# A change to a kernel

A Trainium2 kernel in raw Bass. Each change is traced through the code before it is run; then its result is given, and at the end why.

## The inputs

From the reference program:

~~~python
D_MODEL = 1024
BATCH = 1
SEQ = 512
DEPTH = 1
DEC_BATCH = 8
DEC_SEQ = 8
PAST_LEN = 4096
PAGE_SIZE = 128
BRANCH_W = 512
CHUNK = 128
GM_GROUPS = 8
GM_HD = BRANCH_W // GM_GROUPS
RW_HEADS = 8
RW_HD = BRANCH_W // RW_HEADS
RW_W_LORA = 64
RW_A_LORA = 64
RW_G_LORA = 128
RW_COLS = 3 * BRANCH_W + RW_W_LORA + RW_A_LORA + RW_G_LORA
XA_HEADS = 4
XA_HD = BRANCH_W // XA_HEADS
N_MEM = 256
N_BRANCH = 3
IN_COLS = 2 * BRANCH_W + RW_COLS + BRANCH_W + N_BRANCH * D_MODEL
IN_SPLITS = (BRANCH_W, 2 * BRANCH_W, 2 * BRANCH_W + RW_COLS, 3 * BRANCH_W + RW_COLS)
RW_SPLITS = (BRANCH_W, 2 * BRANCH_W, 3 * BRANCH_W, 3 * BRANCH_W + RW_W_LORA,
             3 * BRANCH_W + RW_W_LORA + RW_A_LORA)
N_GROUPS = 4
EXP_PER_GROUP = 8
EXP_TOPK = 2
EXP_FF = 512
RMS_EPS = 1e-6
LN_EPS = 1e-5
GN_EPS = 64e-5
kernel_name = "hybrid_gmlp_rwkv7_memxattn_hiermoe_step"
~~~

The reference program's inputs, by name, type and shape:

~~~text
x_prompt: float32 [1, 512, 1024]
x_sample: float32 [8, 8, 1024]
state_rwkv_S: float32 [1, 8, 8, 64, 64]
state_rwkv_shift: float32 [1, 8, 1792]
cache_mem_k: float32 [1, 8, 256, 4, 128]
cache_mem_v: float32 [1, 8, 256, 4, 128]
mem_prompt: float32 [1, 256, 1024]
norm1_g: float32 [1, 1024]
w_in: float32 [1, 1024, 6400]
gate_b: float32 [1, 3072]
gm_ln_g: float32 [1, 512]
gm_ln_b: float32 [1, 512]
gm_ws: float32 [1, 8, 128, 128]
gm_bs: float32 [1, 8, 128]
rw_mu: float32 [1, 1792]
rw_w0: float32 [1, 512]
rw_w2: float32 [1, 64, 512]
rw_a0: float32 [1, 512]
rw_a2: float32 [1, 64, 512]
rw_g2: float32 [1, 128, 512]
rw_k_k: float32 [1, 512]
rw_k_a: float32 [1, 512]
rw_r_k: float32 [1, 8, 64]
rw_lnx_g: float32 [1, 512]
rw_lnx_b: float32 [1, 512]
xa_wk: float32 [1, 1024, 512]
xa_wv: float32 [1, 1024, 512]
w_branch: float32 [1, 3, 512, 1024]
w_out: float32 [1, 1024, 1024]
norm2_g: float32 [1, 1024]
rg_w: float32 [1, 1024, 4]
rg_b: float32 [1, 4]
re_w: float32 [1, 4, 1024, 8]
re_b: float32 [1, 4, 8]
e_wg: float32 [1, 4, 8, 1024, 512]
e_wu: float32 [1, 4, 8, 1024, 512]
e_wd: float32 [1, 4, 8, 512, 1024]
final_g: float32 [1024]
~~~

## The kernel

This version passes the check below. Parts that the changes do not touch are left out, as marked.

~~~python
from contextlib import ExitStack
import concourse.bass as bass
import concourse.mybir as mybir
import numpy as np
from concourse.alu_op_type import AluOpType as ALU
ACT = mybir.ActivationFunctionType
AX = mybir.AxisListType
F32 = mybir.dt.float32
F32R = mybir.dt.float32r
I32 = mybir.dt.int32
U32 = mybir.dt.uint32
D = 1024
KD = D // 128
SEQ = 512
DB, DS = 8, 8
NS = DB * DS
NT = SEQ + NS
W = 512
NB = W // 128
TILES = [(128 * t, 128) for t in range(SEQ // 128)] + [(SEQ, NS)]
# ... lines 21 to 32 left out
CAP = 64
# ... lines 34 to 45 left out
class Steps:
    def __init__(self, sem, names, ahead=0):
        self.sem, self.names, self.at, self.ahead = sem, list(names), {}, ahead
        self.next = 0
        for n, name in enumerate(self.names):
            assert name not in self.at, name
            self.at[name] = n + 1
    def done(self, instruction, name):
        assert self.names[self.next % len(self.names)] == name, (self.names[self.next % len(self.names)], name)
        self.next += 1
        instruction.then_inc(self.sem, 1)
    def wait(self, engine, name, i=0):
        value = i * len(self.names) + (self.ahead * len(self.names) + self.at[name])
        if isinstance(i, int):
            engine.wait_ge(self.sem, value)
        else:
            await_round(engine, self.sem, value)
    def before(self, engine, name, i):
        await_round(engine, self.sem, i * len(self.names) + ((self.ahead - 1) * len(self.names) + self.at[name]))
class Sequence:
    def __init__(self, engine, sem):
        self.engine, self.sem, self.base, self.n = engine, sem, 0, 0
# ... lines 68 to 80 left out
    def add(kind, src, width, parts, tiles=KD):
# ... lines 82 to 103 left out
def build(nc, x_prompt, x_sample, state_rwkv_S, state_rwkv_shift, cache_mem_k, cache_mem_v, mem_prompt,
# ... lines 105 to 110 left out
    with ctx:
# ... lines 112 to 122 left out
        def sem(name):
            return ctx.enter_context(nc.semaphore(name))
        banks8 = ctx.enter_context(nc.psum_tensor("bank", [128, 8, 512], F32))
        psum = [banks8[:, b, :] for b in range(8)]
        def pair(u, m):
            return banks8[:, 4 * (u % 2) + 2 * m:4 * (u % 2) + 2 * m + 2, :]
# ... lines 129 to 140 left out
        before = sb("before", [128, 128])
# ... lines 142 to 192 left out
        sq = [sb(f"sq{b}", [128, NT], F32, z + 2304 * b) for b in range(NB)]
# ... lines 194 to 263 left out
        iota_i = sb("iota_i", [128, CAP], I32, z + 25344)
        iota_f = sb("iota_f", [128, CAP], F32, z + 25600)
        far = sb("far", [128, SPAN * CAP * EX // 128], I32, z + 25856)
        cu = z
        def route_tile(name, shape, dtype=F32):
            nonlocal cu
            n = 4
            for s in shape[1:]:
                n *= s
            t = sb(name, shape, dtype, cu)
            cu += (n + 31) // 32 * 32
            return t
# ... lines 276 to 281 left out
        mi = [route_tile(f"mi{n}", [128, 5, 8], U32) for n in range(3)]
# ... lines 283 to 286 left out
        eid = route_tile("eid", [128, 2, 5])
        oh12 = route_tile("oh12", [128, 2, 5, EX])
        sel = route_tile("sel", [128, 6, EX])
        post = route_tile("post", [128, 2, 5, EX])
        slot12 = route_tile("slot12", [128, 2, 5])
        row_f = route_tile("row_f", [128, 2, 2, 5])
        row_i = route_tile("row_i", [128, 2, 2, 5], I32)
        place1 = route_tile("place1", [128, 2 * 5, CAP])
        row1 = route_tile("row1", [128, 2 * 5, 2, EX])
        empty = route_tile("empty", [128, 2 * EX])
# ... lines 297 to 299 left out
        sg = sb("sg", [CAP, FF], F32, z3 + 45056)
        h2 = sb("h2", [CAP, FF], F32, z3 + 47104)
        ht = [sb(f"ht{n}", [128, 4, CAP], F32, z3 + 49152 + 1024 * n) for n in range(2)]
# ... lines 303 to 306 left out
        wcol = route_tile("wcol", [128, 2 * 5, CAP])
        late = route_tile("late", [128, 2, 2 * 5])
# ... lines 309 to 320 left out
        addr = route_tile("addr", [128, 2, 5], U32)
# ... lines 322 to 326 left out
        ig = route_tile("ig", [128, 1], U32)
        is_ = route_tile("is_", [128, 1], U32)
# ... lines 329 to 335 left out
        y_d = nc.dram_tensor("expert_outputs", (2 * NT, D), F32, kind="Internal").ap()
        xn2_rows = xn2_d.rearrange("t (a d) -> (t a) d", a=2)
        y_rows = y_d.rearrange("t (a d) -> (t a) d", a=2)
        tab_d = nc.dram_tensor("token_lists", (SPAN * CAP * EX, 1), I32, kind="Internal").ap()
# ... lines 340 to 344 left out
        first_unit = {k: kinds.index(k) for k in kinds}
# ... lines 346 to 355 left out
        Steps.constant = consts_ready
# ... lines 357 to 369 left out
        act_n1 = Steps(sem("act_n1"), ["table", ("sq", 0), ("root", 0), ("sq", 1), ("root", 1)] + both("hi", 0)
                       + [("sq", 2), ("root", 2)] + both("hi", 1) + [("sq", 3), ("root", 3)] + both("hi", 2) + [("sq", 4), ("root", 4)]
                       + both("hi", 3) + both("hi", 4) + ["par", "bs"])
        dve_n1 = Steps(sem("dve_n1"), ["clear", ("xn", 0), ("xn", 1)] + both("lo", 0) + [("xn", 2)] + both("lo", 1) + [("xn", 3)] + both("lo", 2)
# ... lines 374 to 385 left out
        dve_r = Steps(sem("dve_r"), ["prev"] + [("mixed", b) for b in MIX[0:6]] + [("sum", b) for b in range(NB)] + ["floor", "norm"]
# ... lines 387 to 409 left out
        STATE = FIRST + [x for c in range(1, NC) for x in [("x", c), ("u", c), ("y", c), ("s", c)]]
        pe_st = Steps(sem("pe_st"), [("s0", b) for b in range(NB)] + STATE + ["sfin"])
        act_st = Steps(sem("act_st"), [("s0", b) for b in range(NB)] + [x for x in STATE if x[0] != "s"] + ["sfin"])
# ... lines 413 to 416 left out
        act_gn = Steps(sem("act_gn"), [("sq", 0), ("root", 0), ("affine", 0), ("sq", 1, 0), ("sq", 1, 1), "xsm", ("root", 1),
                                       ("affine", 1, 0), ("affine", 1, 1)])
        dve_gn = Steps(sem("dve_gn"), [("centre", 0), ("bv", 0), ("var", 0), ("inverse", 0), ("unit", 0), ("add", 0), ("o", 0),
# ... lines 420 to 423 left out
        act_g = Steps(sem("act_g"), ["w0", "w1", "ws", "root"] + [("o", t) for t in range(5)])
# ... lines 425 to 447 left out
        scattered = [sem("scattered0"), sem("scattered1")]
        yb_loaded = [[sem(f"yb{t}_{k}_loaded") for k in range(2)] for t in range(5)]
# ... lines 450 to 452 left out
        pe_o = Steps(sem("pe_o"), [(x[0], c, *x[1:]) for c in range(OUTS) for x in
                                   [("part", 0), ("part", 1), ("part", 2)] + ROWS_STEPS[0] + [("part", 3)] + sum(ROWS_STEPS[1:], [])])
        act_o = Steps(sem("act_o"), [(w, c, t) for c in range(OUTS) for w, t in
                                     [("sq", 0), ("sq", 1), ("ht", 0), ("sq", 2), ("ht", 1), ("sq", 3), ("ht", 2), ("ht", 3),
                                      ("sq", 4), ("ht", 4)]])
# ... lines 458 to 461 left out
        act_t = Steps(sem("act_t"), ["root"] + [("x2", t) for t in range(5)] + ["exp_g", "exp_e", "weights"])
        dve_t = Steps(sem("dve_t"), ["clear", "sumsq", "ms", "rstd", "lg", "dg", "sel", "places", "rows", "lists", "addr", "de", "c12", "weights"])
# ... lines 464 to 467 left out
                                   + ([("d", e - 1)] if e else []) + ([("ht", e)] if e < EX else [])])
        act_e = Steps(sem("act_e"), [("silu", e) for e in range(EX)])
        dve_e = Steps(sem("dve_e"), [x for e in range(EX + 1) for x in ([("xs", 0)] if e == 0 else [])
                                     + ([("xs", e + 1)] if e + 1 < EX else []) + ([("h", e)] if e < EX else []) + ([("y", e - 1)] if e else [])
                                     + ([("ht", e)] if e < EX else [])])
        act_f = Steps(sem("act_f"), [("scaled", t) for t in range(4)] + [("sq", 0), ("root", 0), ("scaled", 4)]
                      + [x for t in range(1, 5) for x in (("sq", t), ("root", t))])
        dve_f = Steps(sem("dve_f"), ["clear"] + [("pair", t) for t in range(4)] + [("sum", 0), ("pair", 4)]
                      + [x for t in range(1, 5) for x in (("sum", t), ("inverse", t - 1), ("y", t - 1))]
                      + [("inverse", 4), ("y", 4)])
        wgu = [w[0].rearrange("g e (k p c) f -> (g e) p k (c f)", k=2, c=4) for w in (e_wg, e_wu)]
        wdn = e_wd[0].rearrange("g e (k p c) d -> (g e) p k (c d)", k=2, c=2)
        def moe_sp(sp):
            def load(e, n, halves=(0, 1)):
# ... lines 482 to 486 left out
            sp.dma_start(fgb[:, :], final_g.rearrange("(a d) -> a d", a=1).to_broadcast([128, D])).then_inc(fg_loaded, 16)
# ... lines 488 to 510 left out
            for n in range(2):
                sp.wait_ge(scattered[n], 16 * (EX // 2 - 1))
            sp.wait_ge(cleared, 32)
            general_sp(sp)
            for t, (t0, tn) in enumerate(TILES):
# ... lines 516 to 518 left out
            for t in range(4):
                dve_f.wait(sp, ("y", t))
                sp.dma_start(y_prompt[0, 128 * t:128 * t + 128, :], h[:, t, :]).then_inc(stored, 16)
            dve_f.wait(sp, ("y", 4))
            sp.dma_start(y_sample.rearrange("b t d -> (b t) d"), h[0:NS, 4, :]).then_inc(stored, 16)
            sp.wait_ge(stored, 16 * (6 + NB + 5))
        def idle_products(pe, bank, n):
            for _ in range(n):
# ... lines 527 to 558 left out
        def out_act(act, c):
# ... lines 560 to 562 left out
            def square(t):
                tn = TILES[t][1]
                dve_o.wait(act, ("h", c, t))
                if t or c:
                    act_o.wait(act, ("sq", c, t - 1) if t else ("sq", c - 1, 4))
# ... lines 568 to 588 left out
        def out_dve(dve, c):
# ... lines 590 to 601 left out
            else:
                dve.memset(lg8[:, :, :], -1e30)
                dve_t.done(dve.memset(sel[:, :, :], 0.0), "clear")
                act_o.wait(dve, ("sq", c, 4))
# ... lines 606 to 612 left out
        def moe_pe(pe):
# ... lines 614 to 704 left out
            for t in range(5):
# ... lines 706 to 708 left out
                if t == 4:
                    dve_f.wait(pe, ("sum", 0))
# ... lines 711 to 714 left out
        def moe_act(act, seq):
            dve_t.wait(act, "ms")
            act_t.done(act.activation(rstd[:, 0:5], ssq[:, 0:5], ACT.Sqrt), "root")
            dve_t.wait(act, "rstd")
            dve_o.wait(act, ("h", OUTS - 1, 4))
            for t, (t0, tn) in enumerate(TILES):
                act_t.done(act.activation(x2[0:tn, t, :], h[0:tn, t, :], ACT.Identity, scale=rstd[0:tn, t:t + 1]), ("x2", t))
            for t, (t0, tn) in enumerate(TILES):
# ... lines 723 to 738 left out
            act.activation(rstd[:, 5:6], ones[:, 0:1], ACT.Sqrt)
            def scaled(t):
                tn = TILES[t][1]
                act.wait_ge(yb_loaded[t][0], 16)
                act_f.done(act.activation(yb[t][0:tn, 0:D], yb[t][0:tn, 0:D], ACT.Identity, scale=c12[0:tn, 0, t:t + 1]), ("scaled", t))
            for t in range(4):
                scaled(t)
            for t, (_, tn) in enumerate(TILES):
                if t == 1:
                    scaled(4)
                dve_f.wait(act, ("sum", t))
                if t >= 1:
                    act_f.wait(act, ("sq", t - 1))
                act_f.done(act.activation(sqx[0:tn, :], h[0:tn, t, :], ACT.Square, accum_out=ssq[0:tn, t:t + 1]), ("sq", t))
                act_f.wait(act, ("sq", t))
                act_f.done(act.activation(rstd[0:tn, t:t + 1], ssq[0:tn, t:t + 1], ACT.Sqrt, bias=rstd[0:tn, 6:7], scale=1.0 / D),
                           ("root", t))
        def moe_dve(dve, seq):
            act_t.wait(dve, "root")
# ... lines 758 to 762 left out
            def wide(ap, n):
                return ap.unsqueeze(2).to_broadcast([128, 5, n])
            def iota5(n):
                return iota_f[:, 0:n].unsqueeze(1).to_broadcast([128, 5, n])
# ... lines 767 to 769 left out
            seq(dve.tensor_tensor(lg[:, :, :], lg[:, :, :], rb[:, :].unsqueeze(1).to_broadcast([128, 5, n36]), ALU.add))
            dve_t.done(dve.tensor_copy(lg8[:, :, 0:NG], lg[:, :, 0:NG]), "lg")
            dve_t.wait(dve, "lg")
            def top(src, n):
# ... lines 774 to 776 left out
                for t in range(5):
                    last = dve.max_index(mi[n][:, t, :], mx[n][:, t, :], src[:, t, :])
                seq(last)
                seq(dve.tensor_copy(ix[:, n, :], mi[n][:, :, 0]))
# ... lines 781 to 783 left out
            seq(dve.tensor_tensor(les4[:, :, :, :], lg[:, :, NG:n36].rearrange("p t (g e) -> p t g e", e=NE),
                                  ohg[:, :, :].unsqueeze(3).to_broadcast([128, 5, NG, NE]), ALU.mult))
# ... lines 786 to 790 left out
            for k in range(2):
                last = dve.scalar_tensor_tensor(eid[:, k, :], ix[:, 0, :], float(NE), ix[:, 1 + k, :], ALU.mult, ALU.add)
# ... lines 793 to 796 left out
            dve.tensor_tensor(sel[:, 0:4, :], oh12[:, 0, 0:4, :], oh12[:, 1, 0:4, :], ALU.add)
            dve_t.done(dve.tensor_tensor(sel[0:NS, 4, :], oh12[0:NS, 0, 4, :], oh12[0:NS, 1, 4, :], ALU.add), "sel")
            flat12 = oh12[:, :, :, :].rearrange("p k t e -> p (k t) e")
            for n in range(2):
                dve.tensor_tensor(row1[:, :, n, :], flat12,
                                  row_f[:, n, :, :].rearrange("p k t -> p (k t)").unsqueeze(2).to_broadcast([128, 10, EX]), ALU.mult)
            pe_t.wait(dve, "pos")
            seq(dve.tensor_tensor(post[:, :, :, :], oh12[:, :, :, :],
                                  psum[5][:, 0:5 * EX].rearrange("p (t e) -> p t e", e=EX).unsqueeze(1).to_broadcast([128, 2, 5, EX]),
                                  ALU.mult))
            dve_t.done(dve.tensor_reduce(slot12[:, :, :], post[:, :, :, :], AX.X, ALU.add), "places")
            dve_t.wait(dve, "places")
            dve_t.done(dve.tensor_tensor(place1[:, :, :], iota_f[:, :].unsqueeze(1).to_broadcast([128, 10, CAP]),
                                         slot12[:, :, :].rearrange("p k t -> p (k t)").unsqueeze(2).to_broadcast([128, 10, CAP]),
                                         ALU.is_equal), "rows")
            dve.tensor_copy(cnt[:, :], psum[5][:, 5 * EX:6 * EX])
            seq(dve.scalar_tensor_tensor(eid[:, :, :], slot12[:, :, :], float(EX), eid[:, :, :], ALU.mult, ALU.add))
            pe_t.wait(dve, "lists")
            seq(dve.tensor_scalar(empty[:, :], psum[6][:, 0:2 * EX], 0.0, float(NOWHERE), ALU.is_equal, ALU.mult))
# ... lines 816 to 828 left out
            dve_t.done(dve.tensor_tensor(c12[:, 1, :], c12[:, 0, :], pg[:, 3, :], ALU.mult), "c12")
            dve_t.wait(dve, "c12")
            chosen = oh12[:, :, :, EX - 2:EX].rearrange("p k t i -> p i (k t)")
            def for_both(ap):
                return ap.rearrange("p k t -> p (k t)").unsqueeze(1).to_broadcast([128, 2, 10])
            seq(dve.scalar_tensor_tensor(late[:, :, :], for_both(slot12[:, :, :]), 1.0, chosen, ALU.add, ALU.mult))
            seq(dve.scalar_tensor_tensor(late_row[:, :, :], late[:, :, 0:5], -1.0, late[:, :, 5:10], ALU.add, ALU.add))
            seq(dve.tensor_tensor(late[:, :, :], for_both(c12[:, :, :]), chosen, ALU.mult))
            seq(dve.tensor_tensor(late_c[:, :, :], late[:, :, 0:5], late[:, :, 5:10], ALU.add))
            seq(dve.tensor_tensor(wcol[:, :, :], iota_f[:, :].unsqueeze(1).to_broadcast([128, 10, CAP]),
                                  late_row[:, :, :].rearrange("p i t -> p (i t)").unsqueeze(2).to_broadcast([128, 10, CAP]), ALU.is_equal))
            dve_t.done(dve.tensor_tensor(wcol[:, :, :], wcol[:, :, :],
                                         late_c[:, :, :].rearrange("p i t -> p (i t)").unsqueeze(2).to_broadcast([128, 10, CAP]),
                                         ALU.mult), "weights")
            def normed(to):
                return dve.tensor_tensor(to[:, :, :].rearrange("p c (f n) -> p c f n", n=CAP),
                                         psum[2][:, :].rearrange("p (c f n) -> p c f n", c=4, n=CAP),
                                         g2x[:, :, :].rearrange("p f c -> p c f").unsqueeze(3).to_broadcast([128, 4, 2, CAP]), ALU.mult)
# ... lines 847 to 852 left out
            for e in range(EX + 1):
# ... lines 854 to 860 left out
                if e:
                    pe_m.wait(dve, ("d", e - 1))
                    if e >= 3:
                        dve.wait_ge(scattered[(e - 1) % 2], 16 * ((e - 1) // 2))
                    dve_e.done(dve.tensor_copy(yo[(e - 1) % 2][:, :], psum[4 + (e - 1) % 2][:, :]), ("y", e - 1))
                if e < EX:
# ... lines 867 to 869 left out
                    dve_e.done(dve.tensor_copy(ht[e % 2][:, :, :], psum[3][:, 0:256].rearrange("p (f n) -> p f n", n=CAP)), ("ht", e))
            general_dve(dve)
            dve_f.done(dve.memset(rstd[:, 6:7], RMS_EPS), "clear")
            def final(t):
                tn = TILES[t][1]
                act_f.wait(dve, ("root", t))
                dve_f.done(dve.reciprocal(rstd[0:tn, t:t + 1], rstd[0:tn, t:t + 1]), ("inverse", t))
                dve_f.wait(dve, ("inverse", t))
                dve_f.done(dve.scalar_tensor_tensor(h[0:tn, t, :], h[0:tn, t, :], rstd[0:tn, t:t + 1], fgb[0:tn, :],
                                                    ALU.mult, ALU.mult), ("y", t))
            def pair(t):
                tn = TILES[t][1]
                act_f.wait(dve, ("scaled", t))
                dve.wait_ge(yb_loaded[t][1], 16)
                dve_f.done(dve.scalar_tensor_tensor(yb[t][0:tn, 0:D], yb[t][0:tn, D:2 * D], c12[0:tn, 1, t:t + 1], yb[t][0:tn, 0:D],
                                                    ALU.mult, ALU.add), ("pair", t))
            dve.wait_ge(fg_loaded, 16)
            for t in range(4):
                pair(t)
            for t, (_, tn) in enumerate(TILES):
                if t == 1:
                    pair(4)
                dve_f.wait(dve, ("pair", t))
                pe_y.wait(dve, ("mix", t))
                for c in range(2):
                    cols = slice(512 * c, 512 * c + 512)
                    last = dve.tensor_tensor(h[0:tn, t, cols], psum[MIX_BANK[t][c]][0:tn, :], yb[t][0:tn, cols], ALU.add)
                dve_f.done(last, ("sum", t))
# ... lines 898 to 900 left out
        def moe_pool(pool, seq):
            act_m.wait(pool, ("oh", 2))
            dve_m.wait(pool, ("ol", 2))
            pool.iota(iota_i[:, :], [[1, CAP]], base=0, channel_multiplier=0)
# ... lines 905 to 912 left out
            act_o.wait(pool, ("sq", OUTS - 1, 4))
# ... lines 914 to 917 left out
            def gather(e):
                if e >= 2:
                    pe_m.wait(pool, ("t", e - 2))
                pool.indirect_dma_start(xg[e % 2][:, :], None, xn2_rows, bass.IndirectOffsetOnAxis(il[:, 0, e:e + 1].bitcast(U32), 0),
                                        bounds_check=2 * NT - 1, oob_is_err=False).then_inc(gathered[e % 2], 16)
            gather(0)
            for e in (EX - 2, EX - 1):
                pool.indirect_dma_start(y_rows, bass.IndirectOffsetOnAxis(il[:, 1, e:e + 1].bitcast(U32), 0), xg[1][:, :], None,
                                        bounds_check=4 * NT - 1, oob_is_err=False).then_inc(cleared, 16)
# ... lines 927 to 929 left out
            for e in range(EX - 2):
                if e + 3 < EX:
                    gather(e + 3)
                dve_e.wait(pool, ("y", e))
                pool.indirect_dma_start(y_rows, bass.IndirectOffsetOnAxis(il[:, 1, e:e + 1].bitcast(U32), 0), yo[e % 2][:, :], None,
                                        bounds_check=4 * NT - 1, oob_is_err=False).then_inc(scattered[e % 2], 16)
            general_pool(pool, seq)
        more_loaded, more_gathered, more_scattered = sem("more_loaded"), sem("more_gathered"), sem("more_scattered")
        pe_n = Steps(sem("pe_n"), ["t", "gu", "ht", "y"])
        act_n = Steps(sem("act_n"), ["silu", "ht"])
        dve_n = Steps(sem("dve_n"), ["xs", "h", "y"])
        pool_n = Steps(sem("pool_n"), ["index"])
        MORE = SPAN - 1
        def some_overflow(engine):
            return engine.value_load(most_i[0:1, 0:1], min_val=0, max_val=NT) > CAP
        def general_sp(sp):
            with sp.If(some_overflow(sp)):
                pe_m.wait(sp, ("d", EX - 1))
                sp.wait_ge(listed, 160)
                for p in (0, 64):
                    sp.dma_start(tab[p:p + 64, :, :], tab_d.rearrange("(j s e) a -> s j (e a)", j=SPAN, s=CAP)).then_inc(tab_loaded, 16)
# ... lines 951 to 956 left out
        def general_pe(pe):
            with pe.If(some_overflow(pe)):
                with pe.Fori(0, EX) as e:
                    with pe.Fori(0, MORE) as j:
# ... lines 961 to 969 left out
                        for f in range(4):
                            mm = pe.transpose(psum[3][:, CAP * f:CAP * f + CAP], h2[:, 256 * (f // 2) + f % 2:256 * (f // 2) + 256:2], ident[0:CAP, 0:CAP])
# ... lines 972 to 975 left out
        def general_act(act):
            dve_e.wait(act, ("h", EX - 1))
            with act.If(some_overflow(act)):
                with act.Fori(0, EX) as e:
                    with act.Fori(0, MORE) as j:
# ... lines 981 to 984 left out
                        act_n.done(act.activation(ht[0][:, :, :], psum[3][:, 0:256].rearrange("p (f n) -> p f n", n=CAP), ACT.Copy), "ht")
# ... lines 986 to 1006 left out
        def general_pool(pool, seq):
            for n in range(2):
                pool.wait_ge(scattered[n], 16 * (EX // 2 - 1))
            dve_t.wait(pool, "addr")
            pool.wait_ge(far_stored, 16)
            with pool.If(some_overflow(pool)):
# ... lines 1013 to 1017 left out
                with pool.Fori(0, EX) as e:
                    with pool.Fori(0, MORE) as j:
# ... lines 1020 to 1024 left out
                        pool.indirect_dma_start(xg[0][:, :], None, xn2_rows, bass.IndirectOffsetOnAxis(ig[:, 0:1], 0),
                                                bounds_check=2 * NT - 1, oob_is_err=False).then_inc(more_gathered, 16)
                        dve_n.wait(pool, "y", r)
                        pool.indirect_dma_start(y_rows, bass.IndirectOffsetOnAxis(is_[:, 0:1], 0), yg[:, :], None,
                                                bounds_check=4 * NT - 1, oob_is_err=False).then_inc(more_scattered, 16)
# ... lines 1030 to 1032 left out
        def _(sp):
            def load_unit(u):
                kind, _, (what, where), c0, c1, tiles = units[u]
                if u >= 4:
                    sp.wait_ge(unit_used, u - 3)
                slot, width = ring[:, u % 4, :], c1 - c0
                if what == "merge":
                    b, dp = where
                    c = COL_G + b * D + dp * 256 + c0
                    sp.dma_start(slot[:, 0:KD * width].rearrange("p (k n) -> p k n", n=width),
                                 w_in_v[:, :, c:c + width]).then_inc(slot_loaded[u % 4], 16)
                    c = dp * 256 + c0
                    sp.dma_start(slot[:, KD * width:(KD + NB) * width].rearrange("p (k n) -> p k n", n=width),
                                 w_branch[0, b].rearrange("(k p) n -> p k n", p=128)[:, :, c:c + width])\
                        .then_inc(slot_loaded[u % 4], 16)
                    return
                src = {"in": w_in[0], "wk": xa_wk[0], "wv": xa_wv[0], "out": w_out[0]}[what]
                k0 = tiles * (units[u][1] % 2) if kind in WIDE else 0
                sp.dma_start(slot[:, 0:tiles * width].rearrange("p (k n) -> p k n", n=width),
                             src.rearrange("(k p) n -> p k n", p=128)[:, k0:k0 + tiles, where + c0:where + c1])\
                    .then_inc(slot_loaded[u % 4], 16)
            def load_units(*us):
                for u in us:
                    load_unit(u)
            def store(out, in_):
                sp.dma_start(out, in_).then_inc(stored, 16)
            for t in range(4):
                sp.dma_start(x_sb[:, t, :], x_prompt[0, 128 * t:128 * t + 128, :]).then_inc(x_loaded[t], 16)
                if t == 0:
                    sp.dma_start(g1b[:, :], norm1_g.to_broadcast([128, D])).then_inc(g1_loaded, 16)
                elif t == 2:
                    load_units(0)
# ... lines 1065 to 1075 left out
            load_units(1, 2, 3)
# ... lines 1077 to 1079 left out
            load_units(4, 5, 6)
# ... lines 1081 to 1086 left out
            store(shift_sample_out[0], sho[1:9, :])
            for k in range(NB):
                act_st.wait(sp, ("sn", k))
                store(S_sample_out[0, :, 2 * k:2 * k + 2].rearrange("b p i j -> (p i) b j"), sout[:, :, k, :])
            sp.wait_ge(stored, 16 * (2 + NB))
            load_units(7, 8, 9, 10)
            act_st.wait(sp, "sfin")
            store(S_prompt_out[0, 0].rearrange("(k p) i j -> (p i) k j", p=2), sfin[:, :, :])
            dve_gn.wait(sp, ("o", 1, 1))
            sp.wait_ge(stored, 16 * (3 + NB))
            sp.dma_start(wn[:, :, :], gm_ws[0].rearrange("g t s -> t g s")).then_inc(gm_loaded, 16)
            sp.dma_start(lng[:, 0, :], gm_ln_g.to_broadcast([128, W])).then_inc(gm_loaded, 16)
            sp.dma_start(lng[:, 1, :], gm_ln_b.to_broadcast([128, W])).then_inc(gm_loaded, 16)
# ... lines 1100 to 1103 left out
            load_units(11, 12)
            for m in range(2):
                sp.dma_start(mn[:, m, :], mem_prompt[0, 128 * m:128 * m + 128, :]).then_inc(mem_loaded, 16)
            load_units(13, 14)
            dve_g.wait(sp, ("vn", 4))
            store(gmlp_v_out[0].rearrange("b t w -> (b t) w"), vg[0:NS, 4, :])
            load_units(15, 16, 17, 18)
            act_evac.wait(sp, first_unit["wk"] + 1)
            store(mem_k_out[0, 0].rearrange("(m p) h d -> p m (h d)", p=128), kn[:, :, :])
            load_units(19)
# ... lines 1114 to 1121 left out
            load_units(20)
# ... lines 1123 to 1128 left out
            sp.dma_start(rb[:, 0:NG], rg_b.to_broadcast([128, NG])).then_inc(wr_loaded, 16)
            sp.dma_start(rb[:, NG:NG + EX], re_b.rearrange("a g e -> a (g e)").to_broadcast([128, EX])).then_inc(wr_loaded, 16)
# ... lines 1131 to 1152 left out
        def _(pe):
            def unit(u, between=None, parts=(0, 1)):
                kind, n, _, c0, c1, tiles = units[u]
# ... lines 1156 to 1297 left out
            def norms():
                act_r.wait(pe, ("sq", NB - 1))
# ... lines 1300 to 1361 left out
            def scores(it):
# ... lines 1363 to 1367 left out
                elif it == 2:
                    act_st.wait(pe, ("sn", 0))
# ... lines 1370 to 1400 left out
            def turn_vb(c):
# ... lines 1402 to 1409 left out
                if c == 3:
                    act_st.wait(pe, ("sn", 1))
# ... lines 1412 to 1427 left out
            def x_of(c, bank):
                ready(c)
                if c > 0:
                    dve_st.wait(pe, ("s", c - 1))
                    act_st.wait(pe, ("sn", 2) if c == 1 else ("y", c - 1))
# ... lines 1433 to 1467 left out
            def sample_x(bank):
                ready(SMP)
                act_st.wait(pe, ("s0", NB - 1))
# ... lines 1471 to 1491 left out
            def start_turn(b):
                if b >= 2:
                    act_st.wait(pe, ("s0", b - 2))
# ... lines 1495 to 1514 left out
            for it in range(ROUNDS):
# ... lines 1516 to 1518 left out
                for n in range(6):
# ... lines 1520 to 1528 left out
                    if it == 0:
                        if n < NB:
                            start_turn(n)
                        else:
                            for r in (2 * n - 8, 2 * n - 7):
                                if n == NB:
                                    act_st.wait(pe, ("s0", r + 2))
# ... lines 1536 to 1540 left out
                    elif it == 1:
# ... lines 1542 to 1545 left out
                        elif n == 1:
                            act_st.wait(pe, ("x", SMP))
                            sample_turn(6)
                            act_st.wait(pe, ("x", 0))
                            u_of(0, 7, xt)
                        elif n == 2:
                            act_st.wait(pe, ("xturn", SMP))
                            u_of(SMP, 6, xs_t)
                            act_st.wait(pe, ("u", 0))
# ... lines 1555 to 1558 left out
                        elif n == 3:
                            act_st.wait(pe, ("u", SMP))
# ... lines 1561 to 1566 left out
                        else:
                            act_st.wait(pe, ("y", SMP))
                            sample_s(2, 6)
                            act_st.wait(pe, ("y", 0))
                            sample_s(3, 7)
                    else:
                        prev = PAIRS[it - 1]
                        if n // 3 < len(prev):
# ... lines 1575 to 1577 left out
                            elif n % 3 == 1:
                                act_st.wait(pe, ("x", c))
                                if c == 1:
                                    act_st.wait(pe, ("sn", 3))
                                u_of(c, 7, xt)
                            else:
                                act_st.wait(pe, ("u", c))
                                y_of(c, 6)
                                s_of(c, 7)
                    if it == 4:
# ... lines 1588 to 1594 left out
                        elif n == 2:
                            dve_gn.wait(pe, ("bv", 0))
                            act_gn.wait(pe, ("sq", 0))
# ... lines 1598 to 1602 left out
                        elif n == 4:
                            dve_gn.wait(pe, ("inverse", 0))
# ... lines 1605 to 1620 left out
            act_st.wait(pe, ("y", NC - 1))
# ... lines 1622 to 1627 left out
            act_st.wait(pe, "sfin")
            gn1(("mean", 1, 1), 4, mean_heads, lambda b: o_rw[:, b, 256:NT], (3, 2))
            for n in range(2):
                act_gn.wait(pe, ("sq", 1, n))
# ... lines 1632 to 1636 left out
            dve_gn.wait(pe, ("inverse", 1))
# ... lines 1638 to 1796 left out
        def split_plan():
            done = [0]
            def upto(n, split):
                while done[0] < n:
                    split(done[0])
                    done[0] += 1
            return upto
        def unit_raw(u):
            _, _, _, c0, c1, tiles = units[u]
            return ring[:, u % 4, 0:tiles * (c1 - c0)].rearrange("p (k n) -> p k n", n=c1 - c0)
        def unit_high(u):
            _, _, _, c0, c1, tiles = units[u]
            return wh[:, u % 3, 0:tiles * (c1 - c0)].rearrange("p (k n) -> p k n", n=c1 - c0)
        def unit_low(u):
            _, _, _, c0, c1, tiles = units[u]
# ... lines 1812 to 1823 left out
        def _(act):
            seq = Sequence(act, act_seq)
            upto = split_plan()
            def split(u):
# ... lines 1828 to 1831 left out
            dve_n1.wait(act, "clear")
            act_n1.done(act.activation(rstd[:, 6:7], rstd[:, 7:8], ACT.Sqrt), "table")
            def root(t):
# ... lines 1835 to 1837 left out
                act_n1.wait(act, ("sq", t))
# ... lines 1839 to 1880 left out
            for u in range(RWKV_UNITS):
# ... lines 1882 to 1900 left out
                elif u == 2:
# ... lines 1902 to 1906 left out
                    act_r.done(act.activation(nrm[:, :, :], nrm[:, :, :], ACT.Sqrt), "root")
                elif u == 3:
                    pe_r.wait(act, "shift_in")
                    for b in range(NB):
                        dve_r.wait(act, ("sum", b))
# ... lines 1912 to 1935 left out
            def state(dst, bank, name):
                pe_st.wait(act, name)
                act_st.done(act.activation(dst, heads3(psum[bank][:, 0:256]), ACT.Copy), name)
            def y_row(c):
                return o_rw[:, :, C * c:C * c + C]
            def sample_state(b, bank):
                pe_st.wait(act, ("sn", b))
                act_st.done(act.activation(sout[:, :, b, :], heads3(psum[bank][:, :]), ACT.Copy), ("sn", b))
# ... lines 1944 to 1946 left out
            def turned_kt(it):
                pe_turn.wait(act, ("kt", it))
                for a, c in enumerate(PAIRS[it]):
                    last = act.activation(kt[set_of[c]][:, :, :], halves(5)[:, a], ACT.Copy)
                act_turn.done(last, ("kt", it))
            for it in range(ROUNDS):
                pair_ = PAIRS[it] if it < len(PAIRS) else ()
                if it == 4:
                    upto(first_unit["u"] + 1, split)
                for n in range(6):
                    for c in pair_:
                        if n < levels_of[c] - 1:
                            power(c, n)
                    if pair_ and n == 0:
# ... lines 1961 to 1965 left out
                    if it == 0:
                        if n < NB:
                            pe_st.wait(act, ("s0", n))
                            act_st.done(act.activation(s0t[:, n, :, :], heads3(psum[6 + n % 2][:, :]), ACT.Copy), ("s0", n))
# ... lines 1970 to 2002 left out
                    if it == 4:
                        if n == 1:
                            dve_gn.wait(act, ("centre", 0))
                            act_gn.done(act.activation(gsq[0], o_rw[:, :, 0:256], ACT.Square), ("sq", 0))
                        elif n == 2:
                            dve_gn.wait(act, ("var", 0))
                            act_gn.done(act.activation(gnr[0][:, :, :], gnr[0][:, :, :], ACT.Sqrt), ("root", 0))
                        elif n == 4:
                            dve_gn.wait(act, ("unit", 0))
                            for b in range(NB):
                                last = act.activation(o_rw[:, b, 0:256], o_rw[:, b, 0:256], ACT.Identity,
                                                      bias=par[:, P_LB + b:P_LB + b + 1], scale=par[:, P_LG + b:P_LG + b + 1])
                            act_gn.done(last, ("affine", 0))
            pe_st.wait(act, "sfin")
            act_st.done(act.activation(sfin[:, :, :], heads3(psum[6][:, 0:256]), ACT.Copy), "sfin")
            for n in range(2):
                dve_gn.wait(act, ("centre", 1, n))
                act_gn.done(act.activation(gsq[1][:, 2 * n:2 * n + 2, :], o_rw[:, 2 * n:2 * n + 2, 256:NT], ACT.Square), ("sq", 1, n))
# ... lines 2021 to 2023 left out
            act_gn.done(act.activation(gnr[1][:, :, :], gnr[1][:, :, :], ACT.Sqrt), ("root", 1))
# ... lines 2025 to 2030 left out
            for kind, dst in (("u", ug), ("v", vg)):
                u = first_unit[kind] + 1
                upto(u + 3, split)
# ... lines 2034 to 2038 left out
                for t in (0, 4, 1, 2, 3):
                    tn = TILES[t][1]
# ... lines 2041 to 2056 left out
            act_g.done(act.activation(mv[:, :, 1], mv[:, :, 1], ACT.Sqrt), "root")
            for u in range(first_unit["q"], first_unit["q"] + 2):
                upto(u + 3, split)
# ... lines 2060 to 2152 left out
        def _(dve):
            seq = Sequence(dve, dve_seq)
            upto = split_plan()
            def split(u):
# ... lines 2157 to 2162 left out
            def normed(t):
                tn = TILES[t][1]
                act_n1.wait(dve, ("root", t))
# ... lines 2166 to 2247 left out
            for u in range(RWKV_UNITS):
# ... lines 2249 to 2256 left out
                if u == 2:
                    for b in range(NB):
                        act_r.wait(dve, ("z", b))
                        dve_r.done(dve.tensor_tensor_scan(sig[b][:, :], restart[:, :], sig[b][:, :], 0.0, ALU.mult, ALU.add), ("sum", b))
# ... lines 2261 to 2263 left out
                    act_r.wait(dve, "root")
# ... lines 2265 to 2289 left out
            def over_i(ap):
                return ap.unsqueeze(2).to_broadcast([128, NB, C])
            def halves(bank):
                return psum[bank][:, :].rearrange("p (x b n) -> p x b n", x=2, n=C)
            def masks(pair_):
                def m_of(c):
                    return 1 if c == SMP else 0
                def up_of(c):
                    return up[:, m_of(c), :, :].unsqueeze(2).to_broadcast([128, 2, NB, C])
# ... lines 2299 to 2325 left out
            own_ = own[:, :].unsqueeze(2).to_broadcast([128, DB, HD])
            def spread(b):
                act_turn.wait(dve, ("kt", 0))
                dve.tensor_tensor(bsp[:, b, :, :], vb[set_of[SMP]][:, 1, b, :].unsqueeze(1).to_broadcast([128, DB, HD]), own_, ALU.mult)
                dve_st.done(dve.tensor_tensor(ksp[:, b, :, :], kt[set_of[SMP]][:, b, :].unsqueeze(1).to_broadcast([128, DB, HD]),
# ... lines 2331 to 2334 left out
                return ap.rearrange("p (x b) n -> p x b n", b=2)
            def g1_banks(bank, n):
                return banks8[:, bank + 2 * n:bank + 2 * n + 2, 0:320]
            for it in range(ROUNDS):
                pair_ = PAIRS[it] if it < len(PAIRS) else ()
                if it == 4:
                    upto(first_unit["u"] + 1, split)
                masks(pair_)
                if it == 0:
                    mixed(10)
                    mixed(11)
                for n in range(6):
# ... lines 2347 to 2352 left out
                    elif it == 1:
                        if n == 2:
                            state(0, 4)
                        elif n == 3:
                            pe_st.wait(dve, ("y", SMP))
                            act_st.wait(dve, ("s0", NB - 1))
                            for b in range(NB):
                                dve_st.done(dve.tensor_tensor(s0t[:, b, :, :], s0t[:, b, :, :],
                                                              wcs[:, b, :].unsqueeze(2).to_broadcast([128, DB, HD]), ALU.mult), ("scale", b))
# ... lines 2362 to 2366 left out
                    if it == 4:
# ... lines 2368 to 2377 left out
                        elif n == 3:
                            act_gn.wait(dve, ("root", 0))
                            dve_gn.done(dve.reciprocal(gnr[0][:, :, :], gnr[0][:, :, :]), ("inverse", 0))
# ... lines 2381 to 2385 left out
                            dve_gn.done(dve.tensor_tensor(o0, o0, g0_rows(gbv[0]), ALU.add), ("add", 0))
                            pe_gn.wait(dve, ("g", 0))
                            dve_gn.wait(dve, ("add", 0))
                            dve_gn.done(dve.tensor_tensor(o0, o0, g0_banks, ALU.mult), ("o", 0))
                    if it == 5 and n == 1:
                        pe_gn.wait(dve, ("bonus", 1))
                        dve_gn.done(dve.tensor_tensor(gbv[1][:, :, :], banks8[:, 0:4, 0:320], pt[:, 2 * NB:3 * NB, 256:NT], ALU.mult), ("bv", 1))
            o1 = [o_rw[:, 2 * n:2 * n + 2, 256:NT] for n in range(2)]
            for n in range(2):
                pe_gn.wait(dve, ("mean", 1, n))
                dve_gn.done(dve.tensor_tensor(o1[n], o1[n], g1_banks(4, n), ALU.subtract), ("centre", 1, n))
            dve_gn.done(dve.tensor_copy(xsm[:, :, NS:2 * NS], xnl[:, :, SEQ:NT].bitcast(F32)), "xsm")
# ... lines 2398 to 2400 left out
            act_gn.wait(dve, ("root", 1))
            dve_gn.done(dve.reciprocal(gnr[1][:, :, :], gnr[1][:, :, :]), ("inverse", 1))
# ... lines 2403 to 2407 left out
                dve_gn.done(dve.tensor_tensor(o1[n], o1[n], gbv[1][:, 2 * n:2 * n + 2, :], ALU.add), ("add", 1, n))
# ... lines 2409 to 2412 left out
            for kind, dst in (("u", ug), ("v", vg)):
                upto(first_unit[kind] + 4, split)
# ... lines 2415 to 2418 left out
            for t in (0, 4, 1, 2, 3):
                tn = TILES[t][1]
# ... lines 2421 to 2424 left out
            act_g.wait(dve, "root")
            dve.wait_ge(gm_loaded, 16 * (3 + DB))
            seq(dve.reciprocal(mv[:, :, 1], mv[:, :, 1]))
            for t, (_, tn) in enumerate(TILES):
# ... lines 2429 to 2437 left out
            def gated(t):
                tn = TILES[t][1]
# ... lines 2440 to 2546 left out
        def _(pool):
# ... lines 2548 to 2583 left out
                pool_r.done(pool.tensor_copy(ends_p[:, b, :], pt[:, b, SEQ:585:9]), ("last", b))
# ... lines 2585 to 2619 left out
~~~

## The check

Each version is built for the chip and then run in the instruction-level simulator with its race detector on. The run must end, and the outputs must be finite and agree with the reference within bounds. A version can fail by a data race, a semaphore race, a deadlock, NaN or inf, wrong values, a read of memory that it has not written, or a refusal by the build. The simulator fills memory that was never written with NaN and refuses most reads of bytes that still belong to an earlier tile.

## Change 1, to the kernel above

~~~diff
--- before.py
+++ after.py
@@ -932,7 +932,7 @@
                     gather(e + 3)
                 dve_e.wait(pool, ("y", e))
                 pool.indirect_dma_start(y_rows, bass.IndirectOffsetOnAxis(il[:, 1, e:e + 1].bitcast(U32), 0), yo[e % 2][:, :], None,
-                                        bounds_check=4 * NT - 1, oob_is_err=False).then_inc(scattered[e % 2], 16)
+                                        bounds_check=4 * NT - 1, oob_is_err=False, compute_op=ALU.add).then_inc(scattered[e % 2], 16)
             general_pool(pool, seq)
         more_loaded, more_gathered, more_scattered = sem("more_loaded"), sem("more_gathered"), sem("more_scattered")
         pe_n = Steps(sem("pe_n"), ["t", "gu", "ht", "y"])
~~~

### Trace

1. The diff has one hunk, in `moe_pool`. The scatter inside `for e in range(EX - 2)` gains `compute_op=ALU.add`. It touches DRAM tensor `y_d` ("expert_outputs", `(2 * NT, D)`, `kind="Internal"`) through `y_rows`, sources `yo[e % 2]`, index column `il[:, 1, e:e + 1]`, and semaphores `scattered[0]` and `scattered[1]`. Shapes, bounds and increments are unchanged.

2. Legality. Is an accumulating indirect DMA allowed from this engine? The issuer is `pool`. The Trainium skill's DMA page ties per-element accumulate to the software path issued from GpSimd, and it names indirect scatter with accumulate-add as a form that exists. `yo` is copied from PSUM F32 and `y_d` is F32, so no cast arises. No refusal follows from the printed lines.

3. Semaphores. EX is N_GROUPS * EXP_PER_GROUP = 32, so e runs over 0..29. Each parity gets 15 scatters, and `scattered[n]` ends at 240. SP and `general_pool` wait for `16 * (EX // 2 - 1)` = 240. In `moe_dve`, the copy of expert e-1 = 2 waits for `scattered[0]` >= 16 * 1, and the copy of expert 29 waits for `scattered[1]` >= 16 * 14 = 224. These are the same counts as before the change, so no wait is starved and none is met early.

4. Source order. `dve_e.wait(pool, ("y", e))` precedes each scatter, so `yo[e % 2]` is complete for e = 0, e = 15 and e = 29. The next copy into the same slot waits on the scatter semaphore, so the source side closes.

5. What does the destination side now do? Before the change the DMA only wrote. Now it reads each destination row, adds, and writes it back. With NT = 512 + 64 = 576, `y_d` has 1152 rows of 1024 floats and `y_rows` has 2304 rows of 512. Who gives these rows a value before expert 0's scatter?

6. The printed writers of `y_rows` are these. The `cleared` pair, `for e in (EX - 2, EX - 1)`, scatters `xg[1]` into rows from `il[:, 1, 30]` and `il[:, 1, 31]`. The changed loop uses columns 0..29. `general_pool` scatters `yg` after both 240 waits, and only under `some_overflow`. The `cleared` pair fills only slots of experts 30 and 31, whose outputs are skipped by the scatter loop and added through `wcol`, `late` and `psum[MIX_BANK...]`. Rows of tokens assigned to experts 0..29 belong to neither of those two lists.

7. Could overlap rescue these rows? Each token choice has one place: `slot12` picks a slot within its expert, `eid` combines slot and expert, and `row1` carries a row for each of the two choices. A row for expert 7 is therefore in column 7 only, and its single write is now an add onto contents nobody set. Before the change this was harmless, since a plain write replaces whatever was there. The lines between the `cleared` pair and the loop (927 to 929) are left out; no printed wait or semaphore shows a full clear of `y_d`, and `cleared` is awaited at exactly 32, the two printed scatters.

8. Race question: scatters e and e+1 can be in flight together, and now each reads as well as writes. The Trainium skill's DMA page warns that an accumulate beside another access of the same bytes loses an update. The lists of two experts name different valid rows, and empty slots carry NOWHERE and are dropped by `bounds_check=4 * NT - 1` = 2303 with `oob_is_err=False`. The `cleared` rows are also disjoint. No shared bytes remain, so this closes on the indices.

9. Following the unset rows: the simulator fills unwritten memory with NaN. Expert 0's rows become NaN + y = NaN in DRAM. SP waits for both 240 counts and `cleared` >= 32; the `yb_loaded` semaphores then gate the readers of `yb[t]`. ACT scales `yb[t][0:tn, 0:D]` by `c12`, DVE combines both halves in `pair(t)`, and `sum` adds the result into `h`. NaN survives each operation and reaches `y_prompt` and `y_sample`.

10. Weighing. Build, counts and order hold. The certain fault on every schedule is an accumulation onto DRAM rows with no earlier value. Its visible form should be NaN at the scatter or in the layer's output. Classification as a read of unwritten memory is the nearest alternative, because the simulator marks such bytes by NaN. An unprinted full clear of `y_d` is the remaining route to a pass. The forecast is NaN.

Verdict before the run: it produces NaN or inf (chance of passing: 8 in 100).

### Result

The version produced NaN or inf.

~~~text
NonfiniteError: expert_outputs has 126976 nan elements, 96.875%
~~~

## Trying a fix

Steps 5 to 7 found this fault: the scatter with `compute_op=ALU.add` reads `y_rows` that nobody set. The message names that tensor, `expert_outputs`; its 126976 NaN elements are 31/32 of 131072, the 96.875%. The repair must zero every row before expert 0's scatter.

~~~diff
--- before.py
+++ after.py
@@ -447,4 +447,5 @@
         gathered = [sem("gathered0"), sem("gathered1")]
         scattered = [sem("scattered0"), sem("scattered1")]
+        zeroed = sem("zeroed")
         yb_loaded = [[sem(f"yb{t}_{k}_loaded") for k in range(2)] for t in range(5)]
         OUTS = D // W
@@ -922,4 +923,7 @@
                                         bounds_check=2 * NT - 1, oob_is_err=False).then_inc(gathered[e % 2], 16)
             gather(0)
+            for n in range(4 * NT // 128):
+                pool.dma_start(y_rows[128 * n:128 * n + 128, :], xg[1][:, :]).then_inc(zeroed, 16)
+            pool.wait_ge(zeroed, 16 * (4 * NT // 128))
             for e in (EX - 2, EX - 1):
                 pool.indirect_dma_start(y_rows, bass.IndirectOffsetOnAxis(il[:, 1, e:e + 1].bitcast(U32), 0), xg[1][:, :], None,
~~~

Eighteen plain DMAs of 128 rows cover all 2304 rows of `y_rows`, and the wait for 288 orders them before the `cleared` pair, every accumulate and any reload of `xg[1]`. That `xg[1]` holds zeros here is likely, from the `cleared` scatters that use it; its fill is left out. One semaphore is added. The remaining risk is that the detector treats two accumulates in flight as overlapping reads and writes. Chance of passing: 77 in 100.

The patched version passed the check.

The run confirms that rows set before the accumulates end the fault in the simulator; the patched version was not run on a chip. The patch cures it, and the accumulate stays. That `xg[1]` holds zeros was a guess at left-out lines, which the pass supports. "The repair must zero every row" is too strong: only rows listed for experts 0 to 29 need it. The new wait holds `pool` until all eighteen clearing DMAs have landed, and the `cleared` pair now likely repeats zeros.

## Why change 1 failed

An accumulating DMA reads its destination, so every row it adds onto needs a value written and landed beforehand. The Trainium skill's DMA page gives the read, and its rule that a dependent DMA waits for the earlier one's completion semaphore gives the order. Before the change a plain write replaced whatever the row held. On a chip (not run), leftover HBM contents would enter the sums.

The trace in hindsight. Steps 5 to 7 decided it: a destination that is now read, and no earlier writer for the rows of experts 0 to 29. The counts recheck: 15 scatters per parity give 240, expert 29's copy waits for 224, `y_rows` has 2304 rows and the bound is 2303.

Step 9 is false in "reaches `y_prompt` and `y_sample`": the run was stopped with the NaN reported in `expert_outputs`, before either of these two was stored. Step 10 offered two places, "at the scatter" and "in the layer's output". The second is wrong, since `expert_outputs` is not an output of the layer. The first is doubtful: the reported size equals 128 rows of 1024, one choice's full token tile, while a scatter carries 128 half-rows of 512. The access that was stopped is therefore likely a load of `yb`, whose lines are left out.

The disjoint lists in step 8 and the value of `NOWHERE` rested on left-out lines. The patched version, which keeps the accumulates in flight together, passed without a race, as step 8 expected. The first result settles the doubt about an unprinted full clear: there was none that reached these rows.

To carry over. When a scatter DMA is changed from a plain write to an accumulate, look for a write that sets every row it adds onto and has landed before it is issued; here the existing clear covered only the rows of two experts.
